# A change to a kernel

A Trainium2 kernel in raw Bass. Each change is traced through the code before it is run; then its result is given, and at the end why.

## The inputs

From the reference program:

~~~python
D_MODEL = 1024
BATCH = 1
SEQ = 1024
DEPTH = 1
DEC_BATCH = 8
DEC_SEQ = 8
PAST_LEN = 4096
PAGE_SIZE = 128
MIX_W = D_MODEL
POOL_W = MIX_W // 2
POOL_WINDOWS = (2, 4, 8, 16)
N_POOL_GROUPS = len(POOL_WINDOWS)
POOL_GROUP_W = POOL_W // N_POOL_GROUPS
POOL_HIST = max(POOL_WINDOWS) - 1
N_HEADS = 8
V_DIM = (MIX_W - POOL_W) // N_HEADS
NOPE_DIM = 64
ROPE_DIM = 32
Q_LORA = D_MODEL // 4
KV_LORA = D_MODEL // 4
IN_W = POOL_W + Q_LORA + KV_LORA + ROPE_DIM
D_FF = 4 * D_MODEL
N_MOD = 6
ROPE_BASE = 10000.0
EPS = 1e-6
Q_BLOCK = 128
SOFTMAX_SCALE = 1.0 / math.sqrt(NOPE_DIM + ROPE_DIM)
NEG_INF = -1e30
kernel_name = "hymba_pool_mla_adaln_decode_step"
_drawn_inputs = setup_inputs
def setup_inputs(seed: int = 0) -> dict:
    key = jax.random.key(seed)
    ks = jax.random.split(key, 32)
    f32 = jnp.float32
    n_pages = PAST_LEN // PAGE_SIZE
    n_used = DEC_BATCH * n_pages
    n_phys = n_used + n_used // 4
    nrm = lambda k, shape, s: jax.random.normal(k, shape, f32) * s
    page_table = jax.random.permutation(ks[0], n_phys)[:n_used].reshape(DEC_BATCH, n_pages).astype(jnp.int32)
    return {
        "x_prompt": nrm(ks[1], (BATCH, SEQ, D_MODEL), 1.0),
        "x_sample": nrm(ks[2], (DEC_BATCH, DEC_SEQ, D_MODEL), 1.0),
        "cache_latent": nrm(ks[3], (DEPTH, n_phys, PAGE_SIZE, KV_LORA), 1.0),
        "cache_krope": nrm(ks[4], (DEPTH, n_phys, PAGE_SIZE, ROPE_DIM), 1.0),
        "state_pool": nrm(ks[5], (DEPTH, DEC_BATCH, POOL_HIST, POOL_W), 1.0),
        "page_table": page_table,
        "c_prompt": nrm(ks[6], (BATCH, D_MODEL), 1.0),
        "c_sample": nrm(ks[7], (DEC_BATCH, D_MODEL), 1.0),
        "w_mod": nrm(ks[8], (DEPTH, D_MODEL, N_MOD * D_MODEL), 0.5 * D_MODEL ** -0.5),
        "b_mod": nrm(ks[9], (DEPTH, N_MOD * D_MODEL), 0.02),
        "g_mix": 1.0 + nrm(ks[10], (DEPTH, D_MODEL), 0.05),
        "w_in": nrm(ks[11], (DEPTH, D_MODEL, IN_W), D_MODEL ** -0.5),
        "g_q": 1.0 + nrm(ks[12], (DEPTH, Q_LORA), 0.05),
        "w_uq": nrm(ks[13], (DEPTH, Q_LORA, N_HEADS, NOPE_DIM + ROPE_DIM), Q_LORA ** -0.5),
        "g_kv": 1.0 + nrm(ks[14], (DEPTH, KV_LORA), 0.05),
        "w_uk": nrm(ks[15], (DEPTH, KV_LORA, N_HEADS, NOPE_DIM), KV_LORA ** -0.5),
        "w_uv": nrm(ks[16], (DEPTH, KV_LORA, N_HEADS, V_DIM), KV_LORA ** -0.5),
        "w_pool": nrm(ks[17], (DEPTH, N_POOL_GROUPS, POOL_GROUP_W, POOL_GROUP_W), POOL_GROUP_W ** -0.5),
        "pool_scale": 1.0 + nrm(ks[18], (DEPTH, POOL_W), 0.1),
        "w_out": nrm(ks[19], (DEPTH, MIX_W, D_MODEL), MIX_W ** -0.5),
        "g_mlp": 1.0 + nrm(ks[20], (DEPTH, D_MODEL), 0.05),
        "w_up": nrm(ks[21], (DEPTH, D_MODEL, D_FF), D_MODEL ** -0.5),
        "w_down": nrm(ks[22], (DEPTH, D_FF, D_MODEL), D_FF ** -0.5),
        "g_final": 1.0 + nrm(ks[23], (D_MODEL,), 0.05),
    }
def setup_inputs(seed=0):
    import zlib
    import numpy as np
    out = dict(_drawn_inputs(seed))
    spreads = {}
    factors = {'cache_latent': 8.0,
     'cache_krope': 8.0,
     'g_q': 8.0,
     'w_uk': 2.96,
     'pool_scale': 3.03,
     'g_mlp': 2.741}
    for name, (base, spread) in spreads.items():
        noise = np.random.default_rng([zlib.crc32(name.encode()), seed]).standard_normal(out[name].shape)
        drawn = base * np.exp(spread * noise) if base else spread * noise
        out[name] = __import__('jax').numpy.asarray(drawn.astype(out[name].dtype))
    for name, factor in factors.items():
        out[name] = (out[name] * factor).astype(out[name].dtype)
    return out
~~~

## The kernel

This version passes the check below. Parts that the changes do not touch are left out, as marked.

~~~python
from contextlib import ExitStack
import concourse.bass as bass
from concourse import mybir
F32 = mybir.dt.float32
F32R = mybir.dt.float32r
I32 = mybir.dt.int32
U32 = mybir.dt.uint32
ALU = mybir.AluOpType
ACT = mybir.ActivationFunctionType
AX_X = mybir.AxisListType.X
RMAX = bass.bass_isa.ReduceOp.max
P = 128
D = 1024
KD = D // P
TP = 1024
PT = TP // P
NB, NS = 8, 8
# ... lines 18 to 21 left out
DN, DR, DV = 64, 32, 64
DQ = DN + DR
C = 256
CC = C // P
# ... lines 26 to 29 left out
PADL = 16
FF = 4096
FG = 4
PAGES = 32
# ... lines 34 to 43 left out
UNITS = [("rope", 0)] + [("latents", n) for n in range(9)] + [("rope", 1)] + [("latents", n) for n in range(9, 16)]
# ... lines 45 to 49 left out
class Chain:
    def __init__(self, eng, sem, settle=None):
        self.eng, self.sem, self.n, self.loop, self.settle = eng, sem, 0, None, settle
    def __call__(self, ins):
        ins.then_inc(self.sem, 1)
        self.n += 1
        self.eng.wait_ge(self.sem, self.n if self.loop is None else self.loop[0] * self.loop[1] + self.n)
# ... lines 57 to 64 left out
def build(nc, x_p, x_s, cache_lat, cache_kr, state, table, c_p, c_s, w_mod, b_mod, g_mix, w_in, g_q, w_uq,
# ... lines 66 to 70 left out
    def sem(name):
        if name not in sems:
            sems[name] = ctx.enter_context(nc.semaphore(name))
        return sems[name]
# ... lines 75 to 110 left out
    idx = sm("idx", [P, NB, 5], U32)
# ... lines 112 to 196 left out
    s_sb = (at("s_sb0", [P, PAGES + 1, 64], F32, X0),
            at("s_sb1", [P, PAGES + 1, 64], F32, R0 + 90112))
    q_cur = at("q_cur", [P, CC, 2 * 64], F32R, X0 + 24832)
    qr_cur = at("qr_cur", [P, 4, 2 * 64], F32R, X0 + 25856)
    latn = at("latn", [P, CC, TS], F32, X0 + 27904)
    latn_c = at("latn_c", [P, CC, NS], F32, X0 + 28416)
    krn_c = at("krn_c", [DR, NS], F32, X0 + 28480)
    idx_c = at("idx_c", [P, 2, 5], U32, X0 + 28512)
# ... lines 205 to 207 left out
    srd = at("srd", [64, 1], F32, X0 + 29344)
    o_b = at("o_b", [64, C], F32, X0 + 29376)
    s_lo = at("s_lo", [P, 2, 256], F32, X0 + 30400)
    lat_new = at("lat_new", [NS, 2, C], F32, X0 + 32448)
    sn_lo = at("sn_lo", [NS, 64], F32, X0 + 34496)
    wuv_all = at("wuv_all", [P, CC, H * DV], F32, R0)
    page = at("page", [P, 2, PAGES, C], F32, R0)
    pkr = at("pkr", [P, 2, PAGES, DR], F32, R0 + 65536)
# ... lines 216 to 238 left out
    psa = ctx.enter_context(nc.psum_tensor("psa", [P, 8 * 512], F32))
    def bank(i):
        return psa[:, 512 * i:512 * i + 512]
# ... lines 242 to 244 left out
    def norm_act(act, x_ready, between):
# ... lines 246 to 266 left out
        act.activation(hhi[:, :, TP:T], sqb[:, 0, :, PL:PL + TS], ACT.Copy).then_inc(sem("n_hi"), 1)
# ... lines 268 to 279 left out
    def norm_dve(v, chain, ready):
        for b, (c0, N) in blocks():
# ... lines 282 to 285 left out
            v.tensor_tensor(s[:, 0, :N], s[:, 0, :N], s[:, 1, :N], ALU.add).then_inc(sem("n_sum"), 1)
# ... lines 287 to 290 left out
        for b, (c0, N) in blocks():
            n = PL if b == 2 else N
            for c in range(KD):
                v.scalar_tensor_tensor(out=sqb[:, b % 2, c, :n], in0=xT[:, c, c0:c0 + n], scalar=A1[:, c, 0:1],
                                       in1=rrb[:, b, :n], op0=ALU.mult, op1=ALU.mult).then_inc(sem("n_t"), 1)
# ... lines 296 to 310 left out
    def add_square(v, n, slot, k, acc, sqc):
        v.wait_ge(sem("n_sq"), 3 + 8 * (k - 1) + n + 1)
        v.tensor_tensor(acc[:, :], acc[:, :], sqc[:, slot, :], ALU.add).then_inc(sem("n_add"), 1)
    def mod_matmuls(pe, w, out, chunks=range(KD)):
# ... lines 315 to 324 left out
    def _(sp):
# ... lines 326 to 332 left out
        for q in range(4):
            with nc.allow_non_contiguous_dma(reason="page numbers"):
                sp.dma_start(ptab[q:q + 4 * PAGES - 3:4, :], table.rearrange("b g -> g b")).then_inc(sem("table_in"), 16)
# ... lines 336 to 372 left out
        sp.dma_start(pool_s[:, 0:HIST - NS, :], state[:, NS:HIST, :]).then_inc(sem("stored"), 16)
        sp.wait_ge(sem("latents"), TT)
# ... lines 375 to 380 left out
        for b in range(NB):
            sp.dma_start(pool_s[b, HIST - NS:HIST, :], hist_s[b * NS:b * NS + NS, :]).then_inc(sem("stored"), 16)
# ... lines 383 to 406 left out
        with sp.Fori(0, NB // 2) as i:
            for u in range(2):
                sp.wait_ge(sem("pv5"), 4 * (2 * i + u) + 4)
                sp.dma_start(lat_new[:, u, :], lat_s[bass.ds((2 * i + u) * NS, NS), :]).then_inc(sem(f"new_in{u}"), 16)
# ... lines 411 to 413 left out
        with sp.Fori(0, KD // 2) as i:
            for u in range(2):
                sp.wait_ge(sem("wo_split"), 2 * i + u + 1)
                sp.dma_start(wraw[:, u, :].rearrange("p (k n) -> p k n", k=KD),
                             w_out3[:, :, bass.ds((2 * i + u) * P, P)]).then_inc(sem(f"wo_in{u}"), 16)
        w_up3 = w_up.rearrange("(k p) n -> p k n", p=P)
        with sp.Fori(0, FF // (FG * P)) as i:
            for j, (kind, f) in enumerate(MLP_JOBS):
                sp.wait_ge(sem("w_split"), 8 * i + j + 1)
                if kind == "up":
                    sp.dma_start(wraw[:, j % 2, :].rearrange("p (k n) -> p k n", k=KD),
                                 w_up3[:, :, bass.ds((FG * i + f) * P, P)]).then_inc(sem(f"w_in{j % 2}"), 16)
                else:
                    sp.dma_start(wraw[:, j % 2, :], w_down[bass.ds((FG * i + f) * P, P), :]).then_inc(sem(f"w_in{j % 2}"), 16)
# ... lines 428 to 435 left out
    def _(g):
        def settle():
            g.sem_inc(sem("settled"), 1)
        chain = Chain(g, sem("pool_chain"), settle)
        def split(hi, lo, src):
            chain(g.tensor_scalar(hi, src, 1.0, 0.0, ALU.mult, ALU.add))
# ... lines 442 to 472 left out
        g.sem_inc(sem("wuk_split"), 1)
        g.sem_inc(sem("cat_done"), 2)
        def store_heads(i, u, w, after):
# ... lines 476 to 478 left out
            settle()
            rows, cols = slice(u * DV, u * DV + DV), slice(w * 512, w * 512 + 512)
            hi, lo = hhi[rows, bass.ds(4 + i, 1), cols], hlo[rows, bass.ds(4 + i, 1), cols]
# ... lines 482 to 484 left out
            settle()
        def split_wuk(hh):
            g.wait_ge(sem("wuk_in"), 16 * (hh + 1))
            g.wait_ge(sem("k_mm"), 2 * hh + 1)
            settle()
            split(wuk_hi[:, :, :], wuk_lo[:, :, :], wuk_raw[:, :, :]).then_inc(sem("wuk_split"), 1)
        def split_v(hh, slot, q):
            if q == 0:
                g.wait_ge(sem("pv_mm"), 2 * hh + 2)
                settle()
            src = v_all[:, 2 * q:2 * q + 2, bass.ds(hh * DV, DV)]
# ... lines 496 to 501 left out
        def heads(i, last):
            for u in range(2):
                hh = 2 * i + u
                more = not (last and u)
                for t in range(PT):
                    n = (t + 1) * P
                    g.wait_ge(sem("rden"), 8 * hh + t + 1)
                    settle()
                    g.tensor_scalar(prob[:, t % 2, :n], prob[:, t % 2, :n], rden[:, t % 2:t % 2 + 1], 1.0,
                                    ALU.mult, ALU.mult).then_inc(sem("p_ready"), 1)
# ... lines 512 to 517 left out
                if more:
                    split_v(hh + 1, 1 - u, 3)
                    g.wait_ge(sem("v_split"), 4 * hh + 8)
                store_heads(i, u, 1, 8)
        with g.Fori(0, H // 2 - 1) as i:
            chain.enter(i, 2 * (1 + 4 + 2))
            heads(i, False)
            chain.leave(H // 2 - 1)
        heads(H // 2 - 1, True)
        barrier(g, 3)
# ... lines 528 to 558 stand in the diff
        with g.Fori(0, KD // 2) as i:
            chain.enter(i, 2)
            for u in range(2):
                g.wait_ge(sem(f"wo_in{u}"), 16 * i + 16)
                g.wait_ge(sem("wo_mm"), 2 * i + u + 1)
# ... lines 564 to 571 stand in the diff
                g.wait_ge(sem(f"w_in{j % 2}"), 64 * i + 16 * (j // 2 + 1))
                if kind == "up":
                    g.wait_ge(sem("up_mm"), 4 * i + f + 1)
                    hi, lo = wr_hi[:, f % 2, :], wr_lo[:, f % 2, :]
                else:
                    if f == 0:
                        g.wait_ge(sem("down_mm"), 8 * i + 1)
                    hi, lo = wd_hi[:, f, :], wd_lo[:, f, :]
                settle()
                split(hi, lo, wraw[:, j % 2, :]).then_inc(sem("w_split"), 1)
            chain.leave(FF // (FG * P))
    @block.tensor
    def _(pe):
# ... lines 585 to 629 left out
        for t in range(TT):
            n = tile_rows(t)
            if t >= 2:
                pe.wait_ge(sem("latents"), t - 1)
            if t % 3 == 0:
                pe.wait_ge(sem("h_ready"), t // 3 + 1)
            for c in range(KD):
                if t == 0 and c % 2 == 0:
                    pe.wait_ge(sem("split"), c // 2 + 1)
                for q, (x, w) in enumerate(products(hhi, hlo, wv_hi, wv_lo)):
                    for half, (w0, w1) in enumerate(((0, C), (C, WT))):
# ... lines 641 to 644 left out
        for m in range(NG):
            pe.wait_ge(sem("split"), 5 + m)
            if m == 1:
                pe.wait_ge(sem("hist_ev"), 1)
                pe.wait_ge(sem("latents"), TT)
# ... lines 650 to 653 left out
            for c in range(KD):
                for q, (w, x) in enumerate(products(wh, wl, hhi, hlo)):
# ... lines 656 to 660 left out
        for t in range(TT):
            n = tile_rows(t)
            pe.wait_ge(sem("latents"), t + 1)
# ... lines 664 to 671 left out
            pe.transpose(bank(5 + t % 2)[0:DR, 0:n], krot[:n, t, :], ident[:n, :n]).then_inc(sem("turned"), 1)
# ... lines 673 to 722 left out
        pe.sem_inc(sem("q_turned"), 1)
        pe.sem_inc(sem("k_mm"), 1)
        pe.sem_inc(sem("pv_mm"), 4)
# ... lines 726 to 764 left out
        def values(hh, u, w):
# ... lines 766 to 769 left out
            for j in range(4 * w + 4):
                c0 = max(0, j - 4 * w) * P
                for q, x in enumerate((ptb_hi, ptb_lo)):
# ... lines 773 to 775 left out
        def heads(i, last):
            for u in range(2):
# ... lines 778 to 800 left out
                pe.sem_inc(sem("settled"), 1)
# ... lines 802 to 810 left out
        for h in range(H):
            for c in range(CC):
                mm = pe.transpose(bank(h // 2)[0:DN, (h % 2) * C + c * P:(h % 2) * C + c * P + P],
# ... lines 814 to 828 left out
        pe.sem_inc(sem("pv5"), 8)
        pe.sem_inc(sem("s_done"), 1)
        pe.sem_inc(sem("s5_mm"), 3)
        def turn_unit(b, u, turns, unit):
            kind, n = UNITS[unit]
            if kind == "latents" and n % 4 == 0:
                pe.wait_ge(sem(f"page_in{u}{n // 4}"), turns)
            pe.wait_ge(sem("t_lo"), 18 * b + unit + 1)
            for k in range(4):
                if kind == "rope":
                    r = 16 * n + 4 * k
                    src = pkr[:, u, r:r + 4, :].rearrange("p r c -> p (r c)")
                else:
                    src = page[:, u, 2 * n + k // 2, (k % 2) * P:(k % 2) * P + P]
                mm = pe.transpose(bank(unit % 3)[:, k * P:k * P + P], src, ident[:, :])
            mm.then_inc(sem("t_mm"), 1)
        def key_scores(b, n):
            pe.wait_ge(sem("t_lo"), 18 * b + max(UNITS.index(("latents", n)), UNITS.index(("rope", n // 8))) + 4)
            if n % 2 == 0:
                pe.wait_ge(sem("s_add"), 8 * b + n // 2 + 1)
            for r in range(2):
                tile = 2 * n + r
                out = bank(3 + n // 2 % 2)[:, (n % 2 * 2 + r) * P:(n % 2 * 2 + r) * P + P]
                kr = slice((tile // 4 % 4) * P, (tile // 4 % 4) * P + P)
                for c in range(CC):
                    cols = slice((2 * r + c) * P, (2 * r + c) * P + P)
                    pe.matmul(out, lr_hi[:, n % 3, cols], q_cur[:, c, :], start=(c == 0), stop=False)
                    pe.matmul(out[:, 0:64], lr_lo[:, n % 3, cols], q_cur[:, c, 0:64], start=False, stop=False)
                pe.matmul(out, kr_hi[:, kr], qr_cur[:, tile % 4, :], start=False, stop=False)
                mm = pe.matmul(out[:, 0:64], kr_lo[:, kr], qr_cur[:, tile % 4, 0:64], start=False, stop=True)
# ... lines 859 to 878 stand in the diff
            pe.wait_ge(sem("s_sum"), b + 1)
            pe.matmul(bank(7)[0:64, 0:2], ssum[:, :], ones[:, 0:2], start=True, stop=True).then_inc(sem("l_mm"), 1)
        def turn_out(b):
            pe.wait_ge(sem("o_b"), b + 1)
            pe.sem_inc(sem("settled"), 1)
# ... lines 884 to 916 stand in the diff
            rows = slice((h % 2) * DV, (h % 2) * DV + DV)
            for c in range(CC):
                mm = pe.matmul(bank(6)[rows, h // 2 * TS:h // 2 * TS + TS], wuv_all[:, c, h * DV:h * DV + DV],
                               oT[:, c, h, :, :].rearrange("p b s -> p (b s)"), start=(c == 0), stop=(c == CC - 1))
        mm.then_inc(sem("at_mm"), 1)
        pe.wait_ge(sem("at_lo"), 1)
        def gemm(wh, wl, x_hi, x_lo, banks, chunks):
            for c in range(chunks):
                for q, (w, x) in enumerate(products(wh(c), wl(c), x_hi, x_lo)):
                    for b, (c0, N) in blocks():
                        mm = pe.matmul(bank(banks + b)[:, :N], w, x[:, c, c0:c0 + N],
                                       start=(c == 0 and q == 0), stop=(c == chunks - 1 and q == 2))
            return mm
        pe.sem_inc(sem("wo_mm"), 2)
        with pe.Fori(0, KD // 2) as i:
            for u in range(2):
                pe.wait_ge(sem("wo_split"), 2 * i + u + 3)
# ... lines 934 to 942 left out
        pe.sem_inc(sem("up_mm"), 2)
        pe.sem_inc(sem("down_mm"), 1)
        def group(i, last):
            for f in range(FG):
                pe.wait_ge(sem("w_split"), 8 * i + MLP_JOBS.index(("up", f)) + 3)
# ... lines 948 to 957 left out
            for n in range(KD):
# ... lines 959 to 962 left out
                def down_of(c):
                    if n == 0:
                        pe.wait_ge(sem("w_split"), 8 * i + MLP_JOBS.index(("down", c)) + 3)
# ... lines 966 to 992 left out
    def _(act):
        chain = Chain(act, sem("act_chain"))
        act.wait_ge(sem("c_copied"), 1)
        act.activation(cE[:, :, :], cT[:, :, :], ACT.Exp, scale=-1.0).then_inc(sem("c_exp"), 1)
        def mod_row(n):
# ... lines 998 to 1000 left out
            act.activation(modrow[:, n % 2, :], bank(4 + n % 2)[0:9, :], ACT.Copy).then_inc(sem("mod_row"), 1)
# ... lines 1002 to 1004 left out
        for t in range(TT):
            n = tile_rows(t)
            act.wait_ge(sem("tile_turned"), 2 * t + 1)
            act.activation(xT[:, 0:4, t * P:t * P + n],
                           bank(2 * (t % 2)).rearrange("p (k n) -> p k n", k=4)[:, :, 0:n], ACT.Copy)\
# ... lines 1010 to 1019 left out
        act.activation(ue_s[:, :, :, 0:HIST],
                       bank(7)[:, 0:NG * NB * HIST].rearrange("p (g b t) -> p g b t", g=NG, b=NB), ACT.Copy)\
# ... lines 1022 to 1042 left out
        for t in range(TT):
# ... lines 1044 to 1050 left out
            act.activation(kr_dst, bank(5 + t % 2)[0:DR, 0:n], ACT.Copy).then_inc(sem("turned_hi"), 1)
        act.wait_ge(sem("hist_back"), 1)
        act.wait_ge(sem("split"), 10)
        act.activation(hist_p[:, :], bank(4)[0:HIST, :], ACT.Copy).then_inc(sem("hist_new"), 1)
# ... lines 1055 to 1079 left out
        act.activation(kT_hi[DN:DQ, :], krr[DN:DQ, 0:TP], ACT.Copy).then_inc(sem("kr_hi"), 1)
        act.sem_inc(sem("exp"), 2)
        def q_hi(hh):
            for w in range(2):
                act.wait_ge(sem("q_turned"), 2 * hh + w + 2)
                act.activation(qT_hi[:, 512 * w:512 * w + 512], bank(4 + w)[0:DQ, :], ACT.Copy).then_inc(sem("q_hi"), 1)
        def k_hi(hh):
            for w in range(2):
                act.wait_ge(sem("k_mm"), 2 * hh + w + 2)
                act.activation(kT_hi[0:DN, 512 * w:512 * w + 512], bank(6 + w)[0:DN, :], ACT.Copy)\
                   .then_inc(sem("k_hi"), 1)
        def turned_hi(hh, t, group):
            for j0 in range(0, t + 1, 4):
                nb = min(j0 + 4, t + 1) - j0
# ... lines 1094 to 1096 left out
                act.activation(ptb_hi[:, j0:j0 + nb, (t % 4) * P:(t % 4) * P + P],
                               bank(PT_BANKS[group % 3])[:, 0:nb * P].rearrange("p (k n) -> p k n", k=nb), ACT.Copy)\
# ... lines 1099 to 1101 left out
        def out_lo(hh, w):
            act.wait_ge(sem("pv_mm"), 2 * hh + w + 5)
            act.wait_ge(sem("o_sum"), 2 * hh + w + 1)
            act.activation(o_lo[:, w, :], bank(2 + w)[DV:P, :], ACT.Copy).then_inc(sem("o_lo_done"), 1)
        def heads(i, last):
            for u in range(2):
                hh = 2 * i + u
                group = 0
                for t in range(PT):
# ... lines 1111 to 1117 left out
                    if t == 4:
                        act.wait_ge(sem("mod_mm"), hh + 5)
                        act.activation(modrow[:, 0, :], bank(2)[0:9, :], ACT.Copy).then_inc(sem("mod_row"), 1)
# ... lines 1121 to 1134 left out
        for k in range(4):
            act.wait_ge(sem("wukT_mm"), k + 1)
            act.activation(wukT[:, 2 * k:2 * k + 2, :], bank(k)[0:DN, :].rearrange("p (h c) -> p h c", h=2), ACT.Copy)\
               .then_inc(sem("wukT_ev"), 1)
        act.wait_ge(sem("qsT_ev"), 1)
        for q in range(4):
            ev = act.activation(qr4[q * DR:q * DR + DR, :], qsT[DN:DQ, :], ACT.Copy)
        chain(ev)
        act.activation(qr_hl[:, :, 0:64].rearrange("p b (h s) -> p b h s", h=H),
                       qr4[:, :].rearrange("p (h b s) -> p b h s", h=H, b=NB), ACT.Copy).then_inc(sem("qr_hi"), 1)
        for c in range(CC):
            act.wait_ge(sem("ql_mm"), c + 1)
            act.activation(q_hl[:, c, :, 0:64].rearrange("p b (h s) -> p b h s", h=H),
                           bank(5 + c).rearrange("p (h b s) -> p b h s", h=H, b=NB), ACT.Copy).then_inc(sem("ql_hi"), 1)
        barrier(act, 4)
        def fix_q(b):
            act.wait_ge(sem("s_done"), b + 1)
            for c in range(CC):
                act.activation(q_cur[:, c:c + 1, :], q_hl[:, c, bass.ds(b, 1), :].bitcast(F32), ACT.Copy)
            for q in range(4):
                rows = slice(q * DR, q * DR + DR)
                act.activation(qr_cur[rows, q:q + 1, :], qr_hl[rows, bass.ds(b, 1), :].bitcast(F32), ACT.Copy)
            act.activation(latn_c[:, :, :], latn[:, :, bass.ds(b * NS, NS)], ACT.Copy)
            act.activation(krn_c[:, :], krn[:, bass.ds(b * NS, NS)], ACT.Copy).then_inc(sem("q_set"), 1)
        def unit_hi(b, unit):
            kind, n = UNITS[unit]
            act.wait_ge(sem("t_mm"), 18 * b + unit + 1)
            if kind == "rope":
# ... lines 1163 to 1167 left out
            act.activation(dst, bank(unit % 3), ACT.Copy).then_inc(sem("t_hi"), 1)
        def scores_lo(b, q):
            act.wait_ge(sem("s5_mm"), 16 * b + 2 * q + 5)
            act.wait_ge(sem("s_add"), 8 * b + q + 1)
            act.activation(s_lo[:, q % 2, :].rearrange("p (k n) -> p k n", k=4),
                           bank(3 + q % 2).rearrange("p (k n) -> p k n", k=4)[:, :, 64:128], ACT.Copy)\
               .then_inc(sem("s5_lo"), 1)
        def exponentials(b, u, k):
            r0, r1 = EXP_PARTS[k]
            act.wait_ge(sem("sub5"), 3 * b + k + 1)
            act.activation(s_sb[u][:, r0:r1, :], s_sb[u][:, r0:r1, :], ACT.Exp, scale=SCALE).then_inc(sem("exp5"), 1)
        def phase(b, u, a, w):
            nb = b + 1
            if not a:
                for k in range(3):
                    exponentials(b, u, k)
                return
            fix_q(nb)
            for unit, (kind, n) in enumerate(UNITS):
                unit_hi(nb, unit)
                if kind == "latents" and n >= 3 and n % 2:
                    scores_lo(nb, (n - 3) // 2)
                if w and kind == "latents" and 1 <= n <= 3:
# ... lines 1191 to 1202 stand in the diff
        act.dma_start(xT[:, :, :].rearrange("p k t -> p (k t)"), x_scr).then_inc(sem("x_back"), 16)
        act.activation(hhi[:, 4:8, TP:T], bank(6)[:, 0:4 * TS].rearrange("p (k n) -> p k n", k=4), ACT.Copy)\
           .then_inc(sem("at_hi"), 1)
        with act.Fori(0, KD // 2) as i:
            for u in range(2):
                n = 2 * i + u
                act.wait_ge(sem("wo_ev"), n + 3)
                square(act, n, u, 1, sqc1, xT[:, bass.ds(n, 1), :])
        for b, (c0, N) in blocks():
            act.wait_ge(sem("n_total"), 3 + b + 1)
# ... lines 1213 to 1215 left out
        act.activation(hhi[:, :, TP:T], zs[:, :, :], ACT.Copy).then_inc(sem("n_hi"), 1)
# ... lines 1217 to 1220 left out
        def group(i, last):
# ... lines 1222 to 1229 left out
            if last:
                for n in range(KD):
# ... lines 1232 to 1234 left out
                    act.activation(xT[:, n, :], xT[:, n, :], ACT.Copy, scale=vecT[:, V_FIN + n:V_FIN + n + 1])\
# ... lines 1236 to 1244 left out
        for t in range(TT):
# ... lines 1246 to 1249 left out
            act.activation(yst[:n, t % 4, 0:512], bank(2 * (t % 2))[:n, :], ACT.Copy, scale=rr2[:n, 2 * t:2 * t + 1])\
               .then_inc(sem("left"), 1)
    @block.vector
    def _(v):
        chain = Chain(v, sem("dve_chain"))
        tt = v.tensor_tensor
# ... lines 1256 to 1259 left out
        v.tensor_copy(mask_new[:, :], cst[0:NS, K_NEW:K_NEW + 64])
# ... lines 1261 to 1267 left out
        for j in range(5):
            v.tensor_scalar(idx[:, :, j], pf[:, :], 16.0 if j < 4 else 4.0, cst[:, K_OFF + j:K_OFF + j + 1], ALU.mult, ALU.add)
# ... lines 1270 to 1272 left out
        tt(siluT[:, :, :], cT[:, :, :], cE[:, :, :], ALU.mult).then_inc(sem("silu"), 1)
        def modulate(n0, src):
            rows = slice(n0, n0 + 4)
            return tt(modT[:, rows, 0:9], src[:, 0:36].rearrange("p (m n) -> p m n", m=4),
                      vecT[:, rows].unsqueeze(2).to_broadcast([P, 4, 9]), ALU.add)
# ... lines 1278 to 1287 left out
        def scaled(A, m, g):
            chain(v.tensor_scalar_add(A[:, :, :], modT[:, m:m + KD, 0:9], 1.0))
            chain(tt(A[:, :, :], A[:, :, :], vecT[:, g:g + KD].unsqueeze(2).to_broadcast([P, KD, 9]), ALU.mult))
# ... lines 1291 to 1298 left out
        def rotate(out, x, cos, sin, t1, t2, shape):
            h = DR // 2
            tt(t1, x, cos.to_broadcast(shape) if shape else cos, ALU.mult)
            tt(t2[..., 0:h], x[..., h:], sin[..., 0:h].to_broadcast(shape[:-1] + [h]) if shape else sin[..., 0:h], ALU.mult)
            chain(tt(t2[..., h:], x[..., 0:h], sin[..., h:].to_broadcast(shape[:-1] + [h]) if shape else sin[..., h:],
                     ALU.mult))
            return tt(out, t1, t2, ALU.add)
        for t in range(TT):
# ... lines 1307 to 1310 left out
            v.scalar_tensor_tensor(out=cqn[:n, t, :], in0=left[:n, 0:C], scalar=rsq[:n, t, 0:1], in1=gq_b[:n, :],
                                   op0=ALU.mult, op1=ALU.mult)
            v.scalar_tensor_tensor(out=lat[:n, t, :], in0=right[:n, 0:C], scalar=rsq[:n, t, 1:2], in1=gkv_b[:n, :],
                                   op0=ALU.mult, op1=ALU.mult)
            rotate(krot[:n, t, :], right[:n, C:C + DR], rope[:n, 0, t, :], rope[:n, 1, t, :], kt1[:n, :], kt2[:n, :], None)\
                .then_inc(sem("latents"), 1)
        def pool_raw(g):
# ... lines 1318 to 1323 left out
            for k in range(g + 1):
                s = 1 << k
                a, a_s = bufs[k % 2]
                first = 2 * s - 1
# ... lines 1328 to 1336 left out
            first = d[:, PADL:2 * PADL]
            chain(tt(first, have[0][:, PADL:2 * PADL], cnt[:, g, :], ALU.mult))
            tt(first, first, src[:, PADL:2 * PADL], ALU.subtract).then_inc(sem("d_raw"), 1)
# ... lines 1340 to 1359 left out
        for t in range(TT):
# ... lines 1361 to 1365 left out
            rotate(x, x, rope[:n, 0:1, t, :], rope[:n, 1:2, t, :],
                   qrt[:n, 0, :].rearrange("p (h d) -> p h d", h=H), qrt[:n, 1, :].rearrange("p (h d) -> p h d", h=H),
                   [n, H, DR]).then_inc(sem("q_rotated"), 1)
# ... lines 1369 to 1374 left out
        def pool_out(g):
            for b, (c0, N) in blocks():
                v.wait_ge(sem("pool_hi"), 3 * g + b + 1)
                v.scalar_tensor_tensor(out=hlo[:, g, c0:c0 + N], in0=bank(U_BANKS[g % 2][b])[:, 0:N],
                                       scalar=vecT[:, V_POOL + g:V_POOL + g + 1], in1=hhi[:, g, c0:c0 + N].bitcast(F32),
                                       op0=ALU.mult, op1=ALU.subtract).then_inc(sem("pool_lo"), 1)
# ... lines 1381 to 1389 left out
        tt(kT_lo[DN:DQ, :], krr[DN:DQ, 0:TP], kT_hi[DN:DQ, :].bitcast(F32), ALU.subtract).then_inc(sem("kr_lo"), 1)
        v.sem_inc(sem("pt_lo"), 3)
        v.sem_inc(sem("o_sum"), 2)
        def q_lo(hh):
            for w in range(2):
                cols = slice(512 * w, 512 * w + 512)
                v.wait_ge(sem("q_hi"), 2 * hh + w + 1)
                tt(qT_lo[:, cols], bank(4 + w)[0:DQ, :], qT_hi[:, cols].bitcast(F32), ALU.subtract).then_inc(sem("q_lo"), 1)
        def k_lo(hh):
            for w in range(2):
                cols = slice(512 * w, 512 * w + 512)
                v.wait_ge(sem("k_hi"), 2 * hh + w + 1)
                tt(kT_lo[0:DN, cols], bank(6 + w)[0:DN, :], kT_hi[0:DN, cols].bitcast(F32), ALU.subtract)\
                    .then_inc(sem("k_lo"), 1)
        def turned_lo(hh, t, group):
            for j0 in range(0, t + 1, 4):
                nb = min(j0 + 4, t + 1) - j0
                cols = slice((t % 4) * P, (t % 4) * P + P)
                v.wait_ge(sem("pt_hi"), 12 * hh + group + 1)
                tt(ptb_lo[:, j0:j0 + nb, cols],
                   bank(PT_BANKS[group % 3])[:, 0:nb * P].rearrange("p (k n) -> p k n", k=nb),
                   ptb_hi[:, j0:j0 + nb, cols].bitcast(F32), ALU.subtract).then_inc(sem("pt_lo"), 1)
# ... lines 1412 to 1416 left out
        def out_sum(hh, u, w):
            v.wait_ge(sem("o_lo_done"), 2 * hh + w + 1)
            v.wait_ge(sem("cat_done"), 2 * hh + w + 1)
            tt(o_sum[u * DV:u * DV + DV, w, :], bank(2 + w)[0:DV, :], o_lo[:, w, :], ALU.add).then_inc(sem("o_sum"), 1)
        def heads(i, last):
            for u in range(2):
                hh = 2 * i + u
                group = 0
                for t in range(PT):
# ... lines 1426 to 1429 left out
                    v.tensor_scalar(nmx[:, s], mx[:, s], -SCALE, 0.0, ALU.mult, ALU.add).then_inc(sem("neg"), 1)
# ... lines 1431 to 1444 left out
                tt(modT[:, bass.ds(16 + 4 * hh, 4), 0:9], bank(2)[:, 0:36].rearrange("p (m n) -> p m n", m=4),
                   vecT[:, bass.ds(16 + 4 * hh, 4)].unsqueeze(2).to_broadcast([P, 4, 9]), ALU.add)\
# ... lines 1447 to 1458 left out
        tt(latn[:, :, :], latT_hi[:, :, TP:T].bitcast(F32), latT_lo[:, :, TP:T].bitcast(F32), ALU.add)
        v.memset(qr_cur[:, :, :].bitcast(F32), 0.0)
        v.wait_ge(sem("qr_hi"), 1)
        tt(qr_hl[:, :, 64:128].rearrange("p b (h s) -> p b h s", h=H),
           qr4[:, :].rearrange("p (h b s) -> p b h s", h=H, b=NB),
           qr_hl[:, :, 0:64].bitcast(F32).rearrange("p b (h s) -> p b h s", h=H), ALU.subtract)
        for c in range(CC):
            v.wait_ge(sem("ql_hi"), c + 1)
            tt(q_hl[:, c, :, 64:128].rearrange("p b (h s) -> p b h s", h=H),
               bank(5 + c).rearrange("p (h b s) -> p b h s", h=H, b=NB),
               q_hl[:, c, :, 0:64].bitcast(F32).rearrange("p b (h s) -> p b h s", h=H), ALU.subtract)
        barrier(v, 4)
        v.sem_inc(sem("t_lo"), 3)
        v.sem_inc(sem("s_add"), 2)
        v.sem_inc(sem("sn_add"), 1)
        def unit_lo(b, unit):
            kind, n = UNITS[unit]
            v.wait_ge(sem("t_hi"), 18 * b + unit + 1)
            hi, lo = (kr_hi[:, :], kr_lo[:, :]) if kind == "rope" else (lr_hi[:, n % 3, :], lr_lo[:, n % 3, :])
# ... lines 1478 to 1485 stand in the diff
            return s_sb[u][:, :, :].rearrange("p r c -> p c r")
# ... lines 1487 to 1493 stand in the diff
            v.reduce_max(smx[:, :], keys_last(u), axis=AX_X).then_inc(sem("s_max"), 1)
        def minus_max(b, u, k):
            if k == 0:
                v.wait_ge(sem("s_top"), b + 1)
            r0, r1 = EXP_PARTS[k]
            tt(s_sb[u][:, r0:r1, :], s_sb[u][:, r0:r1, :], smb[:, :].unsqueeze(1).to_broadcast([P, r1 - r0, 64]),
               ALU.subtract).then_inc(sem("sub5"), 1)
# ... lines 1501 to 1546 stand in the diff
           ALU.subtract).then_inc(sem("at_lo"), 1)
        def spread_gate(m):
            chain(v.tensor_copy(gate_s[:, :, :].rearrange("p k (b s) -> p k b s", b=NB),
                                modT[:, m:m + KD, 1:9].unsqueeze(3).to_broadcast([P, KD, NB, NS])))
        def residual(banks, n, m):
            x = xT[:, bass.ds(n, 1), :] if not isinstance(n, int) else xT[:, n:n + 1, :]
            gate = modT[:, bass.ds(n + m, 1), 0:1] if not isinstance(n, int) else modT[:, n + m:n + m + 1, 0:1]
            gs = gate_s[:, bass.ds(n, 1), :] if not isinstance(n, int) else gate_s[:, n:n + 1, :]
            chain(tt(tmp_s[:, :].unsqueeze(1), bank(banks + 2)[:, PL:PL + TS].unsqueeze(1), gs, ALU.mult))
            tt(x[:, :, TP:T], x[:, :, TP:T], tmp_s[:, :].unsqueeze(1), ALU.add)
            for b, (c0, N) in blocks():
                w = PL if b == 2 else N
                last = v.scalar_tensor_tensor(out=x[:, :, c0:c0 + w], in0=bank(banks + b)[:, 0:w].unsqueeze(1),
# ... lines 1560 to 1571 stand in the diff
                n = 2 * i + u
                v.wait_ge(sem("wo_mm"), n + 3)
                v.wait_ge(sem("wo_ev"), n + 2)
                residual(3 * u, n, M_G1).then_inc(sem("wo_ev"), 1)
                add_square(v, n, u, 1, acc1, sqc1)
            chain.leave(KD // 2)
        spread_gate(M_G2)
        v.wait_ge(sem("wo_ev"), 2 + KD)
        v.sem_inc(sem("g_sq"), 2)
        v.sem_inc(sem("down_ev"), 2)
# ... lines 1582 to 1585 left out
        def scale_x(c):
            if c >= 3:
                v.wait_ge(sem("h_ready"), 3 + c - 2)
            v.scalar_tensor_tensor(out=z[:, c % 3, :], in0=xT[:, c, 0:TP], scalar=A2[:, c, 0:1], in1=rr1[:, 0:TP],
                                   op0=ALU.mult, op1=ALU.mult).then_inc(sem("n_t"), 1)
        scale_x(0)
        v.wait_ge(sem("n_hi"), 26)
        tt(hlo[:, :, TP:T], zs[:, :, :], hhi[:, :, TP:T].bitcast(F32), ALU.subtract)
        for c in range(KD):
# ... lines 1595 to 1597 left out
            v.scalar_tensor_tensor(out=hlo[:, c, 0:TP], in0=z[:, c % 3, :], scalar=modT[:, M_SH2 + c, 0:1],
                                   in1=hhi[:, c, 0:TP].bitcast(F32), op0=ALU.add, op1=ALU.subtract)\
             .then_inc(sem("h_ready"), 1)
        def group(i, last):
            for f in range(FG):
                for b, (c0, N) in blocks():
                    k = 3 * f + b
                    v.wait_ge(sem("relu"), 12 * i + k + 1)
                    tt(gt[:, k % 2, 0:N], rt[:, k % 2, 0:N], rt[:, k % 2, 0:N], ALU.mult).then_inc(sem("g_sq"), 1)
                    v.wait_ge(sem("g_hi"), 12 * i + k + 1)
                    v.wait_ge(sem("g_sq"), 12 * i + k + 3)
                    tt(g_lo[:, f, c0:c0 + N], gt[:, k % 2, 0:N], g_hi[:, f, c0:c0 + N].bitcast(F32), ALU.subtract)\
# ... lines 1610 to 1628 left out
        for t in range(TT):
# ... lines 1630 to 1633 left out
            v.tensor_scalar(yst[:n, t % 4, 512:], bank(2 * (t % 2) + 1)[:n, :], rr2[:n, 2 * t:2 * t + 1], 1.0,
                            ALU.mult, ALU.mult).then_inc(sem("right"), 1)
# ... lines 1636 to 1647 left out
def _constants():
# ... lines 1649 to 1653 left out
    out[:NS, K_NEW:K_NEW + 64] = np.where(np.arange(NS)[:, None] <= np.arange(64)[None, :] % NS, 0.0, NEG)
    inv = np.power(np.float32(10000.0), -np.arange(0, DR, 2, dtype=np.float32) / np.float32(DR)).astype(np.float32)
    for t in range(TT):
        pos = (t * P + p if t < PT else PAGES * P + p % NS).astype(np.float32)
        ang = (pos[:, None] * inv[None, :]).astype(np.float32)
        cos, sin = np.cos(ang), np.sin(ang)
        out[:, K_COS + t * DR:K_COS + t * DR + DR] = np.concatenate([cos, cos], 1)
        out[:, K_SIN + t * DR:K_SIN + t * DR + DR] = np.concatenate([-sin, sin], 1)
    for g, w in enumerate(WINDOWS):
# ... lines 1663 to 1667 left out
def kernel(**inputs):
# ... lines 1669 to 1673 left out
    for name, shape in list(_SHAPES.items()) + [("consts", (P, K_ALL))]:
        a = _constants() if name == "consts" else np.ascontiguousarray(inputs[name]).reshape(shape)
        arrays[f"in_{name}"] = a
        args.append(nc.dram_tensor(f"in_{name}", a.shape, mybir.dt.from_np(a.dtype), kind="ExternalInput").ap())
    for name, shape, _ in _OUTS:
        args.append(nc.dram_tensor(f"out_{name}", shape, F32, kind="ExternalOutput").ap())
    for name, shape in _SCRATCH():
        args.append(nc.dram_tensor(name, shape, F32, kind="Internal").ap())
# ... lines 1682 to 1684 left out
~~~

## The check

Each version is built for the chip and then run in the instruction-level simulator with its race detector on. The run must end, and the outputs must be finite and agree with the reference within bounds. A version can fail by a data race, a semaphore race, a deadlock, NaN or inf, wrong values, a read of memory that it has not written, or a refusal by the build. The simulator fills memory that was never written with NaN and refuses most reads of bytes that still belong to an earlier tile.

## Change 1, to the kernel above

~~~diff
--- before.py
+++ after.py
@@ -528,31 +528,30 @@
         barrier(g, 4)
         lat_rows = cache_lat.rearrange("n (q r) c -> (n q) (r c)", r=8)
         kr_rows = cache_kr.rearrange("n (q r) c -> (n q) (r c)", r=32)
-        def gather(b, u):
-            g.wait_ge(sem("pv5"), 4 * b + 1)
-            settle()
-            chain(g.tensor_copy(idx_c[:, u:u + 1, :], idx[:, bass.ds(b, 1), :]))
-            g.indirect_dma_start(pkr[:, u, :, :].rearrange("p r c -> p (r c)"), None, kr_rows,
-                                 bass.IndirectOffsetOnAxis(idx_c[:, u, 4:5], 0)).then_inc(sem(f"pkr_in{u}"), 16)
-            for j in range(4):
-                if j:
-                    g.wait_ge(sem("pv5"), 4 * b + j + 1)
-                    settle()
+        def gather(b, u, chunks):
+            for j in chunks:
+                g.wait_ge(sem("pv5"), 4 * b + j + 1)
+                settle()
+                if j == 0:
+                    chain(g.tensor_copy(idx_c[:, u:u + 1, :], idx[:, bass.ds(b, 1), :]))
+                    g.indirect_dma_start(pkr[:, u, :, :].rearrange("p r c -> p (r c)"), None, kr_rows,
+                                         bass.IndirectOffsetOnAxis(idx_c[:, u, 4:5], 0)).then_inc(sem(f"pkr_in{u}"), 16)
                 g.indirect_dma_start(page[:, u, 8 * j:8 * j + 8, :].rearrange("p r c -> p (r c)"), None, lat_rows,
                                      bass.IndirectOffsetOnAxis(idx_c[:, u, j:j + 1], 0)).then_inc(sem(f"page_in{u}{j}"), 16)
         def maxima(b):
             g.wait_ge(sem("s_max"), b + 1)
             settle()
             g.partition_all_reduce(smb[:, :], smx[:, :], P, RMAX).then_inc(sem("s_top"), 1)
-        gather(0, 0)
-        gather(1, 1)
+        gather(0, 0, range(4))
+        gather(1, 1, range(4))
+        maxima(0)
         with g.Fori(0, NB // 2 - 1) as i:
             chain.enter(i, 2)
             for u in range(2):
-                maxima(2 * i + u)
-                gather(2 * i + u + 2, u)
+                gather(2 * i + u + 2, u, (0, 1))
+                maxima(2 * i + u + 1)
+                gather(2 * i + u + 2, u, (2, 3))
             chain.leave(NB // 2 - 1)
-        maxima(NB - 2)
         maxima(NB - 1)
         barrier(g, 5)
         g.sem_inc(sem("wo_split"), 2)
@@ -564,8 +563,9 @@
                 settle()
                 split(wr_hi[:, u, :], wr_lo[:, u, :], wraw[:, u, :]).then_inc(sem("wo_split"), 1)
             chain.leave(KD // 2)
+        g.wait_ge(sem("wo_split"), 2 + KD)
+        g.sem_inc(sem("w_split"), 2)
         g.wait_ge(sem("wo_mm"), 2 + KD)
-        g.sem_inc(sem("w_split"), 2)
         with g.Fori(0, FF // (FG * P)) as i:
             chain.enter(i, 8)
             for j, (kind, f) in enumerate(MLP_JOBS):
@@ -859,20 +859,22 @@
             mm.then_inc(sem("s5_mm"), 1)
         def new_keys(b):
             pe.wait_ge(sem("sn_add"), b + 1)
+            out = bank(7)[0:NS, 3 * P:4 * P]
             for c in range(CC):
-                pe.matmul(bank(5)[0:NS, 0:P], latn_c[:, c, :], q_cur[:, c, :].bitcast(F32), start=(c == 0), stop=False)
-            pe.matmul(bank(5)[0:NS, 0:P], krn_c[:, :], qr_cur[0:DR, 0, :].bitcast(F32), start=False, stop=True)\
+                pe.matmul(out, latn_c[:, c, :], q_cur[:, c, :].bitcast(F32), start=(c == 0), stop=False)
+            pe.matmul(out, krn_c[:, :], qr_cur[0:DR, 0, :].bitcast(F32), start=False, stop=True)\
               .then_inc(sem("s_done"), 1)
         def times_latents(b, u, turns, tiles):
+            out = bank(6 - u)[0:64, 0:C]
             for r in tiles:
                 for k, (r0, _) in enumerate(EXP_PARTS):
                     if r == r0:
                         pe.wait_ge(sem("exp5"), 3 * b + k + 1)
                 if r < PAGES:
-                    mm = pe.matmul(bank(6)[0:64, 0:C], s_sb[u][:, r, :], page[:, u, r, :], start=(r == 0), stop=False)
+                    mm = pe.matmul(out, s_sb[u][:, r, :], page[:, u, r, :], start=(r == 0), stop=False)
                 else:
                     pe.wait_ge(sem(f"new_in{u}"), turns)
-                    mm = pe.matmul(bank(6)[0:64, 0:C], s_sb[u][0:NS, r, :], lat_new[:, u, :], start=False, stop=True)
+                    mm = pe.matmul(out, s_sb[u][0:NS, r, :], lat_new[:, u, :], start=False, stop=True)
                 if r in (7, 15, 23, PAGES):
                     mm.then_inc(sem("pv5"), 1)
         def sums(b):
@@ -884,33 +886,44 @@
             for c in range(CC):
                 mm = pe.transpose(bank(7)[:, P + 64 * c:P + 64 * c + 64], o_b[:, c * P:c * P + P], ident[0:64, 0:64])
             mm.then_inc(sem("oT_mm"), 1)
-        def phase(b, u, a_turns, v_turns):
+        HEAD = 22
+        def phase(b, u, a_turns, prev_turns):
             nb = b + 1
-            if a_turns is not None:
-                pe.wait_ge(sem(f"pkr_in{1 - u}"), a_turns)
-                for unit, (kind, n) in enumerate(UNITS):
-                    turn_unit(nb, 1 - u, a_turns, unit)
-                    if unit == 0:
-                        pe.wait_ge(sem("q_set"), nb + 1)
-                    if kind == "latents" and n >= 1:
-                        key_scores(nb, n - 1)
-                    if v_turns is not None and kind == "latents" and 4 <= n < 15:
-                        times_latents(b, u, v_turns, range(3 * (n - 4), 3 * (n - 4) + 3))
-                        if n == 14:
-                            sums(b)
-                key_scores(nb, 15)
-                new_keys(nb)
-            else:
-                times_latents(b, u, v_turns, range(PAGES + 1))
-                sums(b)
-            if v_turns is not None:
-                turn_out(b)
+            for unit, (kind, n) in enumerate(UNITS):
+                if unit == 0:
+                    pe.wait_ge(sem(f"pkr_in{1 - u}"), a_turns)
+                turn_unit(nb, 1 - u, a_turns, unit)
+                if unit == 0:
+                    pe.wait_ge(sem("q_set"), nb + 1)
+                if kind == "latents" and n >= 1:
+                    key_scores(nb, n - 1)
+                if prev_turns is not None:
+                    if unit <= 4:
+                        first = HEAD + 2 * unit + (unit > 0)
+                        times_latents(b - 1, 1 - u, prev_turns, range(first, first + 2 + (unit == 0)))
+                    if unit == 4:
+                        sums(b - 1)
+                    if unit == 6:
+                        turn_out(b - 1)
+                if b_runs and kind == "latents" and 4 <= n < 15:
+                    times_latents(b, u, None, range(2 * (n - 4), 2 * (n - 4) + 2))
+            key_scores(nb, 15)
+            new_keys(nb)
+        b_runs = False
         phase(-1, 1, 16, None)
+        b_runs = True
+        phase(0, 0, 16, None)
         with pe.Fori(0, NB // 2 - 1) as i:
-            phase(2 * i, 0, 16 * i + 16, 16 * i + 16)
             phase(2 * i + 1, 1, 16 * i + 32, 16 * i + 16)
-        phase(NB - 2, 0, 16 * (NB // 2), 16 * (NB // 2))
-        phase(NB - 1, 1, None, 16 * (NB // 2))
+            phase(2 * i + 2, 0, 16 * i + 32, 16 * i + 16)
+        turns = 16 * (NB // 2)
+        times_latents(NB - 2, 0, turns, range(HEAD, PAGES + 1))
+        sums(NB - 2)
+        times_latents(NB - 1, 1, turns, range(11))
+        turn_out(NB - 2)
+        times_latents(NB - 1, 1, turns, range(11, PAGES + 1))
+        sums(NB - 1)
+        turn_out(NB - 1)
         barrier(pe, 5)
         pe.wait_ge(sem("wuv_in"), 16)
         for h in range(H):
@@ -1191,12 +1204,12 @@
                     exponentials(b, u, n - 1)
             scores_lo(nb, 7)
             act.wait_ge(sem("s_done"), nb + 2)
-            act.activation(sn_lo[:, :], bank(5)[0:NS, 64:128], ACT.Copy).then_inc(sem("sn_lo_done"), 1)
+            act.activation(sn_lo[:, :], bank(7)[0:NS, 3 * P + 64:4 * P], ACT.Copy).then_inc(sem("sn_lo_done"), 1)
         phase(-1, 1, True, False)
+        phase(0, 0, True, True)
         with act.Fori(0, NB // 2 - 1) as i:
-            phase(2 * i, 0, True, True)
             phase(2 * i + 1, 1, True, True)
-        phase(NB - 2, 0, True, True)
+            phase(2 * i + 2, 0, True, True)
         phase(NB - 1, 1, False, True)
         barrier(act, 5)
         act.wait_ge(sem("at_mm"), 1)
@@ -1478,8 +1491,8 @@
             tt(lo, bank(unit % 3), hi.bitcast(F32), ALU.subtract).then_inc(sem("t_lo"), 1)
         def scores_add(b, u, q):
             v.wait_ge(sem("s5_lo"), 8 * b + q + 1)
-            if q == 0:
-                v.wait_ge(sem("pv5"), 4 * b + 4)
+            if q in (0, 6):
+                v.wait_ge(sem("pv5"), 4 * b + (3 if q == 0 else 4))
             tt(s_sb[u][:, 4 * q:4 * q + 4, :], bank(3 + q % 2).rearrange("p (k n) -> p k n", k=4)[:, :, 0:64],
                s_lo[:, q % 2, :].rearrange("p (k n) -> p k n", k=4), ALU.add).then_inc(sem("s_add"), 1)
         def keys_last(u):
@@ -1487,7 +1500,7 @@
         def end_of_scores(b, u):
             chain(v.memset(s_sb[u][:, PAGES, :], NEG))
             v.wait_ge(sem("sn_lo_done"), b + 1)
-            chain(tt(s_sb[u][0:NS, PAGES, :], bank(5)[0:NS, 0:64], sn_lo[:, :], ALU.add))
+            chain(tt(s_sb[u][0:NS, PAGES, :], bank(7)[0:NS, 3 * P:3 * P + 64], sn_lo[:, :], ALU.add))
             tt(s_sb[u][0:NS, PAGES, :], s_sb[u][0:NS, PAGES, :], mask_new[:, :], ALU.add).then_inc(sem("sn_add"), 1)
             v.wait_ge(sem("sn_add"), b + 2)
             v.wait_ge(sem("s_add"), 8 * b + 10)
@@ -1501,46 +1514,48 @@
         def sums(b, u):
             v.wait_ge(sem("exp5"), 3 * b + 3)
             v.reduce_sum(ssum[:, :], keys_last(u), axis=AX_X).then_inc(sem("s_sum"), 1)
-        def normalise(b):
+        def normalise(b, u):
             v.wait_ge(sem("l_mm"), b + 1)
             chain(v.reciprocal(srd[:, :], bank(7)[0:64, 0:1]))
             v.wait_ge(sem("pv5"), 4 * b + 12)
-            v.tensor_scalar(o_b[:, :], bank(6)[0:64, 0:C], srd[:, :], 1.0, ALU.mult, ALU.mult).then_inc(sem("o_b"), 1)
+            v.tensor_scalar(o_b[:, :], bank(6 - u)[0:64, 0:C], srd[:, :], 1.0, ALU.mult, ALU.mult).then_inc(sem("o_b"), 1)
         def keep_out(b):
             v.wait_ge(sem("oT_mm"), b + 1)
             for c in range(CC):
                 v.tensor_copy(oT[:, c, :, bass.ds(b, 1), :],
                               bank(7)[:, P + 64 * c:P + 64 * c + 64].rearrange("p (h o s) -> p h o s", h=H, o=1))
-        def phase(b, u, a, w):
+        def phase(b, u, prev):
             nb = b + 1
-            if a:
-                for unit, (kind, n) in enumerate(UNITS):
-                    unit_lo(nb, unit)
-                    if kind == "latents" and n >= 3 and n % 2:
-                        scores_add(nb, 1 - u, (n - 3) // 2)
-                    if w and kind == "latents" and n <= 2:
-                        minus_max(b, u, n)
-                    if w and kind == "latents" and n == 6:
-                        sums(b, u)
-            else:
-                for k in range(3):
-                    minus_max(b, u, k)
-                sums(b, u)
-            if w:
-                normalise(b)
-            if a:
-                scores_add(nb, 1 - u, 7)
-                end_of_scores(nb, 1 - u)
-            if w:
-                keep_out(b)
-        phase(-1, 1, True, False)
+            for unit, (kind, n) in enumerate(UNITS):
+                unit_lo(nb, unit)
+                if kind == "latents" and n >= 3 and n % 2:
+                    scores_add(nb, 1 - u, (n - 3) // 2)
+                if b_runs and kind == "latents" and n <= 2:
+                    minus_max(b, u, n)
+                if prev and unit == 5:
+                    normalise(b - 1, 1 - u)
+                if prev and unit == 7:
+                    keep_out(b - 1)
+                if b_runs and unit == 8:
+                    sums(b, u)
+            scores_add(nb, 1 - u, 7)
+            end_of_scores(nb, 1 - u)
+        b_runs = False
+        phase(-1, 1, False)
+        b_runs = True
+        phase(0, 0, False)
         with v.Fori(0, NB // 2 - 1) as i:
             chain.enter(i, 2 * 3)
-            phase(2 * i, 0, True, True)
-            phase(2 * i + 1, 1, True, True)
+            phase(2 * i + 1, 1, True)
+            phase(2 * i + 2, 0, True)
             chain.leave(NB // 2 - 1)
-        phase(NB - 2, 0, True, True)
-        phase(NB - 1, 1, False, True)
+        for k in range(3):
+            minus_max(NB - 1, 1, k)
+        normalise(NB - 2, 0)
+        sums(NB - 1, 1)
+        keep_out(NB - 2)
+        normalise(NB - 1, 1)
+        keep_out(NB - 1)
         barrier(v, 5)
         v.wait_ge(sem("at_hi"), 1)
         tt(hlo[:, 4:8, TP:T], bank(6)[:, 0:4 * TS].rearrange("p (k n) -> p k n", k=4), hhi[:, 4:8, TP:T].bitcast(F32),
@@ -1560,12 +1575,12 @@
                                               scalar=gate, in1=x[:, :, c0:c0 + w], op0=ALU.mult, op1=ALU.add)
             return last
         spread_gate(M_G1)
-        v.wait_ge(sem("x_back"), 16)
         v.sem_inc(sem("wo_ev"), 2)
         v.sem_inc(sem("n_add"), 2)
         scaled(A2, M_SC2, V_MLP)
         v.wait_ge(sem("at_mm"), 1)
         chain(v.memset(acc1[:, :], 0.0))
+        v.wait_ge(sem("x_back"), 16)
         with v.Fori(0, KD // 2) as i:
             chain.enter(i, 2)
             for u in range(2):
~~~

### Trace

1. Hunks, in order.
- GpSimd gather: split by chunk; order becomes chunks 0,1 of b+2, `maxima(b+1)`, chunks 2,3. Touches `pv5`, `s_max`, `s_top`, `page`, `pkr`, `idx_c`.
- GpSimd after the `wo` loop: `w_split` +2 now follows a `wo_split` wait and precedes the `wo_mm` wait.
- PE `new_keys`: output moves from bank 5 to bank 7, columns 384:512.
- PE `times_latents`: output is `bank(6 - u)`.
- PE `phase`: tiles 0..21 of batch b run in phase b; tiles 22..32, `sums` and `turn_out` of b-1 run in phase b.
- ACT: `sn_lo` reads bank 7; phases regrouped.
- DVE `scores_add`: waits `pv5` 4b+3 at q=0, 4b+4 at q=6.
- DVE `end_of_scores` reads bank 7; `normalise` reads `bank(6 - u)`; `normalise`, `keep_out` and `sums` move to units 5, 7, 8.
- DVE: `x_back` wait moves later.

2. `pv5` values. It is seeded with 8. Batch k increments at r = 7, 15, 23, 32, giving 4k+9, 4k+10, 4k+11, 4k+12. With `HEAD = 22`, `first` is 22 (three tiles), 25, 27, 29, 31, so 22..32 is covered once. In phase p the tail of p-1 runs at units 0..4 and the head of p at n = 4..14 (r=7 at n=7, r=15 at n=11). Phase 1: 11, 12 (batch 0), then 13, 14 (batch 1). Epilogue: 35, 36 (batch 6), then 37..40. The values stay monotone in batch order.

3. Does a gather overwrite `page[:, u]` while PE reads it? `gather(b, j)` waits `pv5` ≥ 4b+j+1 = 4(b-2)+9+j, the increment after batch b-2's tiles 8j..8j+7. For b=2: 9, 10, 11, 12. Each chunk is released by its last reader. `pkr` of b-2 is read in phase b-3, before value 4(b-2)+9 exists.

4. Does the new order deadlock PE against GpSimd? Phase p turns batch p+1 in slot 1-u while finishing batch p-1 in the same slot.
- `page_in{u}0` of batch p+1 needs 4(p-1)+9, reached in phase p-1.
- Chunk 1 needs 4(p-1)+10, also phase p-1.
- Chunks 2, 3 are needed at n=8 (unit 9) and n=12; they need `pv5` from units 0 and 4 of phase p and stand behind `maxima(p)`.
- `maxima(p)` needs `s_max` p+1 from the end of DVE phase p-1.
- Trip i=0, u=0: gather(2; 0,1) waits 9, 10 from PE phase 0, which needs `exp5` of batch 0, hence `maxima(0)`, issued before the loop. Last trip i=2, u=1: gather(7), `maxima(6)`; then `maxima(7)`. Eight maxima in all.
No cycle appears. `a_turns`: phase 1 waits 32 on slot 0 (second fill, batch 2); phase 2 waits 32 on slot 1 (batch 3); i=2 waits 64. These match the fills.

5. `new_in`: batch p-1 in slot 1-u waits `prev_turns`. SP loads `lat_new` for batch k at `pv5` 4k+4, after batch k-2's r=32. Batch 0: 16; batch 1: 16; batch 6 and 7: 64, which is `turns`. Counts agree.

6. `s_sb` overwrite. `scores_add(nb, q)` writes rows 4q..4q+3, last read by batch nb-2. 4nb+3 = 4(nb-2)+11 covers r ≤ 23, enough for q ≤ 5; 4nb+4 covers r ≤ 32 for q = 6, 7 and the row-32 memset. DVE's own `sums(nb-2)` ran a phase earlier, and PE `sums` has waited on it before the `t_mm` that DVE follows. Closed by those waits.

7. Banks 5 and 6. Batch k accumulates in `bank(6 - u)` across two phases; between barriers 4 and 5 no other printed matmul writes there now. Batch k+2's `start` comes at n=4 of phase k+2 (batch 7's in the epilogue), after `turn_out(k)` waited `o_b` in phase k+1. `ssum`: DVE `sums(p)` at unit 8 follows `keep_out(p-1)`, which waited `oT_mm`, issued after PE `sums(p-1)`. `o_b` of p-1 is written after `keep_out(p-2)` waited `oT_mm`. Ordered.

8. Bank 7 inside the loop. The Trainium skill, "PSUM — Partial Sum Buffer", states that two engines on one bank and quadrant collide even on disjoint columns. Writers: PE `sums` (partitions 0:64), `turn_out` (all), `new_keys` (0:8). Readers: DVE reciprocal, `keep_out`, `end_of_scores`, ACT `sn_lo`.
- `sums(p-1)` at unit 4 against `end_of_scores(p)`: `turn_unit(nb, unit 3)` waits `t_lo` 18nb+4, DVE's unit 0 of the same phase, later than that chained read, itself after ACT's read. Closed.
- `turn_out(p-1)` waits `o_b`, after the chained reciprocal. Closed.
- `keep_out(p-1)` at unit 7 against `new_keys`: `key_scores(nb, 15)` waits `t_lo` of unit 17, and DVE has chained and waited since. Closed.
- The three `new_keys` matmuls are contiguous, so no other `start` clears their bits.

9. Bank 7 in the epilogue: is PE `sums(6)` ordered after the reads of `new_keys(7)`? PE runs `new_keys(7)` (`s_done` 9), then `times_latents(6, 0, 64, range(22, 33))`, then `sums(6)`. The waits between them:
- `exp5` ≤ 21: batch 6 exponentials, done by ACT at n = 1..3 of its phase 6;
- `new_in0` ≥ 64: SP, after `pv5` 28;
- `s_sum` ≥ 7: DVE `sums(6)` at unit 8 of its phase 6.
All were met long before. There is no `turn_unit` here, so the `t_lo` wait that closed step 8 is gone. Meanwhile ACT waits `s_done` 9 and reads `bank(7)[0:NS, 448:512]`, and DVE waits `sn_lo_done` 8 and reads `bank(7)[0:NS, 384:448]`. PE writes `bank(7)[0:64, 0:2]` with no wait on `sn_lo_done` or `sn_add`. Partitions 0:8 lie in quadrant 0 of the written region. Nothing orders the PE write against either read; the first PE wait that implies them is `exp5` of batch 7, in the following `times_latents(NB - 1, ...)`. This is an unordered access pair on one bank and quadrant, with disjoint columns.

10. Rest of the epilogue. DVE `keep_out(6)` reads bank 7; PE `sums(7)` waits `s_sum` 8, but DVE issues `sums(7)` before `keep_out(6)`. PE does `turn_out(6)`, 22 matmuls needing only `exp5` ≤ 24, then `sums(7)` writes `bank(7)[0:64, 0:2]`. `keep_out(6)` carries no increment and nothing PE waits on before `sums(7)` follows it, so that is a second unordered pair in bank 7, quadrants 0 and 1. `turn_out(7)` waits `o_b` 8, after `keep_out(6)` and a chain on DVE.

11. `w_split`. `wo_split` 10 means the last split has read `wraw`; SP's first loads (`w_split` 1, 2) write only `wraw`. The first MLP split writes `wr_hi` after the `wo_mm` 10 wait, which is kept. Safe by those two waits.

12. `x_back`. `spread_gate`, `scaled` and the `acc1` memset now precede the wait; they touch `gate_s`, `modT`, `A2`, `vecT`, `acc1`, not `xT`. The placements of these buffers are left out. `residual` still follows the wait.

13. Weighing. Counts, slots and values agree, and no wait cycle was found. The epilogue drops the `t_lo` waits that guarded bank 7, and DVE there issues `sums(7)` before `keep_out(6)`, leaving two pairs unordered on every schedule: PE `sums(6)` against the ACT and DVE reads of the new-key scores (met first), then PE `sums(7)` against `keep_out(6)`. The columns are disjoint, so values would survive in simulation if only bytes were tracked; by the bank rule of step 8 they are conflicts. The forecast is a data race in the form of a PSUM bank conflict on bank 7.

Verdict before the run: it fails with a data race (chance of passing: 30 in 100).

### Result

The version failed with a data race.

~~~text
PsumBankConflict: PSUM bank conflict (core 0): PE WRITE(psa) and the earlier Activation READ(psa) both use PSUM bank 7, partitions 0-31, and nothing orders them: the earlier instruction is Activation instruction #688 and engine PE is only synchronized with Activation instructions through #685.
Prior Instruction I-7985 : ACT Activation wait:S[s_done]>=R[Activation_tmp_7982] out=[dt.float32@sn_lo_158_set:[[64, 8], [1, 64]]] in=[dt.float32@psa_set+4032:[[4096, 8], [1, 64]], 0, 1, 0] func=ActivationFunctionType.Copy  update:S[sn_lo_done]++1
Current Instruction I-5048 :  PE Matmult wait:S[s_sum]>=7 out=[dt.float32@psa_set+3584:[[4096, 64], [1, 2]]] in=[dt.float32@ones_52_set:[[128, 128], [1, 2]], dt.float32@ssum_153_set:[[64, 128], [1, 64]]] start_tensor_calc=True stop_tensor_calc=True tile_size=(128, 64) tile_position=(0, 0)  update:S[l_mm]++1
~~~

## Trying a fix

Step 9 found it: PE's `sums(6)` matmul, waiting `s_sum` 7, meets ACT's `sn_lo` read (#688; PE knows #685) in bank 7. PE must wait for `sn_add` 9, covering DVE too. Step 10's `sums(7)` pair needs `keep_out(6)` before DVE's `s_sum` 8.

~~~diff
--- before.py
+++ after.py
@@ -919,4 +919,5 @@
         turns = 16 * (NB // 2)
         times_latents(NB - 2, 0, turns, range(HEAD, PAGES + 1))
+        pe.wait_ge(sem("sn_add"), NB + 1)
         sums(NB - 2)
         times_latents(NB - 1, 1, turns, range(11))
@@ -1553,6 +1554,6 @@
             minus_max(NB - 1, 1, k)
         normalise(NB - 2, 0)
+        keep_out(NB - 2)
         sums(NB - 1, 1)
-        keep_out(NB - 2)
         normalise(NB - 1, 1)
         keep_out(NB - 1)
~~~

`sn_add` starts at 1 and batch 7 brings it to 9, after DVE's chained bank 7 read and its `sn_lo_done` wait. The swap restores the loop's order. `keep_out(6)` needs `turn_out(6)`, which needs only the first eleven tiles of batch 7, so no wait cycle appears. The remaining risk is a fault in left-out lines or in another phase that this conflict hid. Chance of passing: 86 in 100.

The patched version passed the check.

The run confirms the `sn_add` cure; the swap was not tested alone, and the patched version was not run on a chip. The patch cures both pairs. Among the overlaps it gives up are PE's `sums(6)` with `end_of_scores(7)` up to its `sn_add` increment, and DVE's `sums(7)` with PE's `turn_out(6)`. The forecast's "needs only the first eleven tiles of batch 7" is false: `turn_out(6)` also waits for `o_b` 7 and stands behind `sums(6)` and its new wait.

## Why change 1 failed

The rule comes from the Trainium skill, "PSUM — Partial Sum Buffer": two engines must not access one bank and 32-partition quadrant unordered, even on disjoint columns. In the passing kernel `new_keys` wrote bank 5 and `sums` wrote bank 7, so the separate banks kept the new-key reads and the sums apart. By that page a chip is harmed if the accesses overlap in time: a collision error and wrong reads (not run).

The trace in hindsight. The forecast of the trace was right. Step 9 decided it, naming the reported pair.

False steps:
- Step 6, "PE `sums` has waited on it before the `t_mm`": for q=0 at unit 4, `turn_unit` precedes `sums(b - 1)`. DVE's own order and the chains in `end_of_scores` cover it.
- Step 8, "DVE has chained": no `chain` lies between units 7 and 17, so only DVE queue order holds.
- Step 10, "needing only `exp5`": r=32 also waits on `new_in1` for 64.

No run reported step 10's second pair. The patched version orders it: `keep_out(NB - 2)` precedes `sums(NB - 1, 1)`. Steps 9 and 10 rested on the left-out `EXP_PARTS`, step 12 on left-out placements.

To carry over. When a change moves an output into a PSUM bank that others already use, or reorders or peels work on a shared bank, check every cross-engine pair on that bank and quadrant again, in the loop and in the epilogue. Waits that ordered a pair only incidentally in the loop body may be missing in the epilogue.
